# A change to a kernel

A Trainium2 kernel in raw Bass. Each change is traced through the code before it is run; then its result is given, and at the end why.

## The inputs

From the reference program:

~~~python
D_MODEL = 2048
BATCH = 1
SEQ = 256
DEPTH = 2
MIX_WIDTH = D_MODEL
HEAD_DIM = 128
ATTN_WIDTH = MIX_WIDTH // 2
N_HEADS = ATTN_WIDTH // HEAD_DIM
POOL_WIDTH = MIX_WIDTH - ATTN_WIDTH
POOL_WINDOWS = (2, 4, 8, 16)
N_POOL_GROUPS = len(POOL_WINDOWS)
POOL_GROUP = POOL_WIDTH // N_POOL_GROUPS
IN_WIDTH = 3 * ATTN_WIDTH + POOL_WIDTH
DILATED_CONFIGS = ((128, 1), (512, 4), (2048, 16))
Q_BLOCK = 64
ROPE_DIM = HEAD_DIM // 4
ROPE_THETA = 500000.0
D_FF = 4 * D_MODEL
EPS = 1e-6
NEG_BIG = -1e30
kernel_name = "hybrid_dilated_attn_multiscale_pool_encoder"
_drawn_inputs = setup_inputs
def setup_inputs(seed: int = 0) -> dict:
    key = jax.random.key(seed)
    ks = jax.random.split(key, 16)
    f32 = jnp.float32
    def gain(k, n):
        return 1.0 + 0.05 * jax.random.normal(k, (DEPTH, n), f32)
    x = jax.random.normal(ks[0], (BATCH, SEQ, D_MODEL), f32)
    positions = jnp.broadcast_to(jnp.arange(SEQ, dtype=jnp.int32), (BATCH, SEQ))
    return {
        "x": x,
        "positions": positions,
        "g_mix_pre": gain(ks[1], D_MODEL),
        "w_in": jax.random.normal(ks[2], (DEPTH, D_MODEL, IN_WIDTH), f32) * D_MODEL ** -0.5,
        "g_attn_out": gain(ks[3], ATTN_WIDTH),
        "w_pool": jax.random.normal(ks[4], (DEPTH, N_POOL_GROUPS, POOL_GROUP, POOL_GROUP), f32) * POOL_GROUP ** -0.5,
        "pool_scale": 1.0 + 0.1 * jax.random.normal(ks[5], (DEPTH, POOL_WIDTH), f32),
        "g_pool_out": gain(ks[6], POOL_WIDTH),
        "w_out": jax.random.normal(ks[7], (DEPTH, MIX_WIDTH, D_MODEL), f32) * MIX_WIDTH ** -0.5,
        "g_mix_post": gain(ks[8], D_MODEL),
        "g_ffn_pre": gain(ks[9], D_MODEL),
        "w_up": jax.random.normal(ks[10], (DEPTH, D_MODEL, D_FF), f32) * D_MODEL ** -0.5,
        "w_down": jax.random.normal(ks[11], (DEPTH, D_FF, D_MODEL), f32) * D_FF ** -0.5,
        "g_ffn_post": gain(ks[12], D_MODEL),
    }
def setup_inputs(seed=0):
    import zlib
    import numpy as np
    out = dict(_drawn_inputs(seed))
    spreads = {}
    factors = {}
    for name, (base, spread) in spreads.items():
        noise = np.random.default_rng([zlib.crc32(name.encode()), seed]).standard_normal(out[name].shape)
        drawn = base * np.exp(spread * noise) if base else spread * noise
        out[name] = __import__('jax').numpy.asarray(drawn.astype(out[name].dtype))
    for name, factor in factors.items():
        out[name] = (out[name] * factor).astype(out[name].dtype)
    return out
~~~

## The kernel

This version passes the check below. Parts that the changes do not touch are left out, as marked.

~~~python
import numpy as np
import concourse.bass as bass
from concourse import mybir
F32 = mybir.dt.float32
F32R = mybir.dt.float32r
I32 = mybir.dt.int32
ALU = mybir.AluOpType
ACT = mybir.ActivationFunctionType
AX = mybir.AxisListType
P = 128
D = 2048
SEQ = 256
DEPTH = 2
T = SEQ // P
# ... lines 15 to 23 left out
CH = 512
# ... lines 25 to 28 left out
CHUNKS = D // CH
HU_B1 = 2 * UNITS_A
HU_B2 = HU_B1 + CHUNKS
HU_F = HU_B2 + CHUNKS
# ... lines 33 to 48 left out
RS_X1, RS_P, RS_A, RS_POST1, RS_X2, RS_POST2 = 0, 2, 3, 4, 6, 8
RS_LAYER = 10
COL_X1, COL_P, COL_A, COL_POST1, COL_X2, COL_POST2 = 0, 2, 4, 6, 8, 10
G_MIX, G_FFN, G_ATTN, G_POOL, G_SCALE, G_LAYER = 0, 16, 32, 40, 48, 56
# ... lines 53 to 56 left out
def post_order(h, t, c):
    return (mix_order(t, c) - (mix_order(t, c) > 5)) if h else min(ff_order(t, c), 6)
POST_LAYER = 14
POST_SLOT = {(1, 0, 3): 0, (1, 1, 2): 1, (1, 1, 3): 0, (0, 0, 3): 0, (0, 1, 3): 1}
# ... lines 61 to 64 left out
XG_SLOTS = 2
T_INIT = POST_LAYER // 2
# ... lines 67 to 69 left out
def build(nc, x_in, positions, g_mix_pre, w_in, g_attn_out, w_pool, pool_scale, g_pool_out,
# ... lines 71 to 87 left out
    h_hi, h_lo = h_both[:, :, 0, :], h_both[:, :, 1, :]
# ... lines 89 to 107 left out
    acc = at("acc", [P, T, D], F32, r_acc)
# ... lines 109 to 125 left out
    xg = at("xg", [P, XG_SLOTS, CH], F32, r_xg)
# ... lines 127 to 132 left out
    gains_d = own("gains_d", [P, 2, DEPTH + 1, KT])
    gains_half = own("gains_half", [P, 3, DEPTH + 1, KT // 2])
    gain = own("gain", [P, G_LAYER])
# ... lines 136 to 141 left out
    rstd = own("rstd", [P, 12])
# ... lines 143 to 156 left out
    t_bank = [nc.alloc_psum_tensor(f"t_bank{n}", [P, CH], F32) for n in range(2)]
    o_bank = nc.alloc_psum_tensor("o_bank", [P, CH], F32)
    ssa_bank = nc.alloc_psum_tensor("ssa_bank", [P, CH], F32)
    sem = nc.alloc_semaphore
    gains_loaded, others_loaded, pos_loaded = (sem("gains_loaded"), sem("others_loaded"),
                                               sem("pos_loaded"))
    ones_made, warm_done = sem("ones_made"), sem("warm_done")
    x_loaded = [sem(f"x_loaded{n}") for n in range(2 * CHUNKS)]
    raw_loaded = [sem(f"raw_loaded{p}") for p in range(RAW)]
    raw_used, h_f_ready = sem("raw_used"), sem("h_f_ready")
    pool_w_loaded = sem("pool_w_loaded")
    post_row_loaded = sem("post_row_loaded")
    stored = sem("stored")
    hi_made, lo_made, w_used = sem("hi_made"), sem("lo_made"), sem("w_used")
    acc_done = sem("acc_done")
    acc_free = [sem(f"acc_free{t}") for t in range(T)]
    tb_done = [sem(f"tb_done{n}") for n in range(2)]
    tb_free = [sem(f"tb_free{n}") for n in range(2)]
    x_ready, xg_ready = sem("x_ready"), sem("xg_ready")
    st_hi, st_lo = sem("st_hi"), sem("st_lo")
    h_hi_made, h_lo_made = sem("h_hi_made"), sem("h_lo_made")
# ... lines 178 to 183 stand in the diff
    ident_made, table_step, count_ready, bias_ready = (sem("ident_made"), sem("table_step"),
                                                      sem("count_ready"), sem("bias_ready"))
    angle_ready, rope_table_ready = sem("angle_ready"), sem("rope_table_ready")
    row_done, row_ready = sem("row_done"), sem("row_ready")
    pooled_made, pooled_hi_made = sem("pooled_made"), sem("pooled_hi_made")
    wp_hi_made = sem("wp_hi_made")
    u_step, pooled_ready, y_done = sem("u_step"), sem("pooled_ready"), sem("y_done")
    y_squared, y_hi_made, y_lo_made = sem("y_squared"), sem("y_hi_made"), sem("y_lo_made")
    y_summed, ssy_done = sem("y_summed"), sem("ssy_done")
    rope_step = sem("rope_step")
    qk_hi_made = sem("qk_hi_made")
    s_done, score_ready, max_ready = sem("s_done"), sem("score_ready"), sem("max_ready")
    exp_done, rden_ready, prob_ready = sem("exp_done"), sem("rden_ready"), sem("prob_ready")
    o_done, o_squared, o_summed = sem("o_done"), sem("o_squared"), sem("o_summed")
    ssa_done = sem("ssa_done")
    def h_cols(t):
        return slice(t * P, (t + 1) * P)
    def c_cols(c):
        return slice(c * CH, (c + 1) * CH)
# ... lines 203 to 209 left out
    def f_out(dst, u, t):
        return dst[:, ld(u * 4, 4), h_cols(t)]
    def f_part(dst, u, b):
        return dst[:, ld(u * 4 + 2 * b, 2), :]
    def h_pair(l, h, i):
        return 2 * (l * 16 + h * 8 + i)
# ... lines 216 to 220 left out
    with nc.Block() as block:
        @block.sync
        def _(sp):
            x_rows = x_in[0].rearrange("(t p) d -> t p d", p=P)
            def load_x(t, c):
                sp.dma_start(x[:, t, c_cols(c)], x_rows[t][:, c_cols(c)]
                             ).then_inc(x_loaded[t * CHUNKS + c], 16)
            def load_half(w, l, row, col, hu, which=range(PAIRS)):
                for p in which:
                    sp.wait_ge(lo_made, hu * PAIRS + p + 1)
                    src = w[ld(l, 1), ld(row + p * 2 * P, 2 * P), ld(col, CH)]
# ... lines 232 to 234 left out
            def load_unit(w, l, row, col, hu):
                load_half(w, l, row, col, hu)
                load_half(w, l, row + HALF_W, col, hu + 1)
# ... lines 238 to 260 left out
            for g in (g_ffn_pre, g_attn_out, g_pool_out, pool_scale):
                n = DEPTH * g.shape[1] // P
# ... lines 263 to 268 left out
            for l in range(DEPTH):
# ... lines 270 to 274 left out
                sp.wait_ge(post_ready, T_INIT + l * POST_LAYER)
# ... lines 276 to 291 left out
                sp.wait_ge(post_ready, T_INIT + l * POST_LAYER + POST_LAYER // 2)
# ... lines 293 to 296 left out
            for t in range(T):
                for c in range(CHUNKS):
                    sp.wait_ge(x_ready, 16 * DEPTH + t * CHUNKS + c + 1)
                    sp.dma_start(out_rows[t][:, c_cols(c)], x[:, t, c_cols(c)]).then_inc(stored, 16)
            sp.wait_ge(stored, 16 * T * CHUNKS)
        @block.tensor
        def _(pe):
            def pair(t, p, hu, half, hi, lo, k0, bank, first, last, result):
# ... lines 305 to 310 left out
                for k in range(2):
                    kt = k0 + 2 * p + k
                    xh, xl = hi[:, kt, h_cols(t)], lo[:, kt, h_cols(t)]
                    wh = in_turn(w_hi[:, slot, c_cols(k)])
                    wl = in_turn(w_lo[:, slot, c_cols(k)])
# ... lines 316 to 322 left out
            def unit(hu, result, hi, lo, before=None, tokens_first=False):
                for n in range(4):
                    t, half = (n // 2, n % 2) if tokens_first else (n % 2, n // 2)
                    for p in range(PAIRS):
                        if before is not None:
                            before(n, p)
                        pair(t, p, hu + half, half, hi, lo, 8 * half, acc_bank[t],
                             half == 0, half == 1, result)
            def turned_unit(hu, result, before=None):
                for n in range(4):
# ... lines 333 to 335 left out
                    for p in range(PAIRS):
# ... lines 337 to 342 left out
                        for m, k, col in places:
                            x_both = h_both[:, 2 * slot + k, :, :]
                            pe.matmul(acc_pair[b][:, m, :], w_hi[:, slot, col:col + P],
                                      x_both.rearrange("p s (a n) -> p s n a", a=2),
                                      start=(slot, k) == (0, 0), stop=False)
                        for m, k, col in places:
                            x_hi = h_both[:, 2 * slot + k, 0, :]
                            mm = pe.matmul(acc_pair[b][:, m, 0:SEQ], w_lo[:, slot, col:col + P],
# ... lines 351 to 356 left out
            def h_turns(l, h, which):
                for i in which:
                    t, c = i // CHUNKS, i % CHUNKS
                    pe.wait_ge(x_ready, l * 16 + 8 * h + i + 1)
                    if i >= 2:
                        pe.wait_ge(h_lo_made, h_pair(l, h, i - 1))
                    for j in range(4):
                        tr = pe.transpose(t_bank[i % 2][:, h_cols(j)],
# ... lines 365 to 367 left out
            def h_first_unit(l, h):
                def before(n, p):
# ... lines 370 to 373 left out
                    pe.wait_ge(h_lo_made, h_pair(l, h, 2 * n + p // 2) + p % 2 + 1)
# ... lines 375 to 378 left out
            def idle_turns(n):
                for j in range(n):
                    pe.transpose(o_bank[:, h_cols(j % 4)], ident[:, :], ident[:, :])
# ... lines 382 to 386 left out
            def x_turn(t, c):
# ... lines 388 to 390 left out
                elif c > 1:
                    pe.wait_ge(h_lo_made, 2 * (2 * (c - 1) + t) + 2)
                for j in range(4):
                    tr = pe.transpose(t_bank[t][:, h_cols(j)],
# ... lines 395 to 400 left out
            def first_slot(t, k):
                mm = pe.matmul(acc_bank[t][:, :], h_f[:, t, k, :], in_turn(raw[:, 0, c_cols(k)]),
# ... lines 403 to 405 left out
            def first_pair(t, s):
                half, p = s // PAIRS, s % PAIRS
                pe.wait_ge(h_lo_made, 2 * (2 * (s // 2) + t) + s % 2 + 1)
                pair(t, p, half, half, h_hi, h_lo, 8 * half, acc_bank[t], False, s == RING - 1, 0)
# ... lines 410 to 434 left out
            for l in range(DEPTH):
# ... lines 436 to 438 left out
                if l > 0:
                    unit(hu0, a0, h_hi, h_lo, h_first_unit(l, 0), True)
                def spread_rstd(n, p):
                    if (n, p) == (0, 2):
                        pe.wait_ge(rstd_ready, T + l * RS_LAYER + RS_X1 + T)
                        for t in range(T):
                            mm = pe.matmul(o_bank[:, h_cols(t)],
                                           rstd[:, COL_X1 + t:COL_X1 + t + 1].to_broadcast([P, P]),
# ... lines 447 to 450 left out
                with pe.Fori(3, 6) as u:
                    unit(hu0 + u * 2, a0 + u, h_hi, h_lo)
                def pool_out(g):
# ... lines 454 to 456 left out
                    for m in range(2):
                        for ct in range(2):
                            out_m = s_bank[g % 2][:, m * SEQ:(m + 1) * SEQ]
                            wh, wl = (part[:, 2 * g + ct, m * P:(m + 1) * P] for part in (wp_hi, wp_lo))
                            ph, pl = (in_turn(part[:, 2 * g + ct, :]) for part in (pooled_hi, pooled_lo))
# ... lines 462 to 473 left out
                def turn_qk(c):
                    if c == 0:
                        pe.wait_ge(rope_step, l * 12 + 12)
                    for e in range(2):
# ... lines 478 to 480 left out
                        for n, first_unit in enumerate((2, 4)):
                            for t in range(T):
                                tr = pe.transpose(
                                    t_bank[e][:, n * SEQ + t * P:n * SEQ + (t + 1) * P],
                                    proj[:, first_unit + h // 4, t, h_cols(h % 4)], ident[:, :])
                        tr.then_inc(tb_done[e], 1)
                def scores(c):
                    for e in range(2):
# ... lines 489 to 493 left out
                        for t in range(T):
                            out_t = s_bank[e][:, t * SEQ:(t + 1) * SEQ]
                            qh, ql = qk_hi[:, e, h_cols(t)], qk_lo[:, e, h_cols(t)]
                            kh, kl = (in_turn(part[:, e, SEQ:2 * SEQ]) for part in (qk_hi, qk_lo))
# ... lines 498 to 501 left out
                def turn_probs(c):
                    for e in range(2):
                        pe.wait_ge(prob_ready, l * HEADS + 2 * c + e + 1)
                        pe.wait_ge(tb_free[e], l * 8 + 2 * c + 1)
                        for kt in range(T):
                            for t in range(T):
                                tr = pe.transpose(
                                    t_bank[e][:, kt * SEQ + t * P:kt * SEQ + (t + 1) * P],
# ... lines 510 to 512 left out
                def mix_values(c):
# ... lines 514 to 519 left out
                    for e in range(2):
                        h = 2 * c + e
                        pe.wait_ge(tb_free[e], l * 8 + 2 * c + 2)
                        for kt in range(T):
                            mm = pe.matmul(o_bank[:, e * SEQ:(e + 1) * SEQ],
                                           proj[:, 6 + h // 4, kt, h_cols(h % 4)],
# ... lines 526 to 541 left out
                unit(hu0 + 12, a0 + 6, h_hi, h_lo, with_v0)
                unit(hu0 + 14, a0 + 7, h_hi, h_lo, with_v1)
# ... lines 544 to 581 left out
                def turn_f(t):
                    pe.wait_ge(f_ready, l * 32 + t + 1)
                    for j in range(4):
                        tr = pe.transpose(t_bank[t][:, h_cols(j)], act_f[:, t, h_cols(j)],
                                          ident[:, :])
                    tr.then_inc(tb_done[t], 1)
                def group(g, first, last):
                    hu = hu0 + HU_F + g * HU_GROUP
                    r = a0 + ACC_F + g * (2 * CHUNKS)
                    if first:
# ... lines 592 to 596 left out
                        unit(hu, r, h_hi, h_lo, up_first, True)
# ... lines 598 to 608 left out
                    def down_last(n, p):
                        if (n, p) in ((2, 3), (3, 2), (3, 3)) and l < DEPTH - 1:
# ... lines 611 to 621 left out
        def _(act):
# ... lines 623 to 627 left out
            def h_hi_pair(bank, g, dst):
                for n in range(2):
                    for j in (2 * n, 2 * n + 1):
                        hi = act.mul(dst[:, j, :], bank[:, h_cols(j)],
                                     gain[:, g + j:g + j + 1])
                    hi.then_inc(h_hi_made, 1)
            def stationary_hi(i, dst, slot, k):
                act.wait_ge(xg_ready, i + 1)
                act.copy(dst, xg[:, slot, :].rearrange("p (k n) -> p k n", k=k)).then_inc(st_hi, 1)
            def h_chunks(l, h, which):
                for i in which:
                    t, c = i // CHUNKS, i % CHUNKS
                    act.wait_ge(tb_done[i % 2], l * TB_LAYER + (0, TB_H2)[h] + i // 2 + 1)
                    h_hi_pair(t_bank[i % 2], (G_MIX, G_FFN)[h] + 4 * c,
                              h_hi[:, 4 * c:4 * c + 4, h_cols(t)])
            def h_squares(l, h, t, which=range(CHUNKS)):
                for c in which:
                    i = t * CHUNKS + c
                    if l or h:
                        act.wait_ge(x_ready, l * 16 + 8 * h + i + 1)
# ... lines 648 to 651 left out
                    act.activation(junk[:, :], x[:, t, c_cols(c)], ACT.Square,
# ... lines 653 to 660 left out
            def h_first_unit(l, h, hu):
                split_hi(hu + 1, 1, (1, 2, 3))
                h_chunks(l, h, (4, 5))
# ... lines 664 to 667 left out
                h_chunks(l, h, (6, 7))
                if not h:
                    h_squares(l, h, 0, (2, 3))
            def take_proj(l, u, t):
                act.wait_ge(rstd_ready, T + l * RS_LAYER + RS_X1 + t + 1)
                result_stands(act, t, l * ACC_LAYER + u, l * HU_LAYER + u * 2 + 1)
                act.mul(halves(proj_out(u, t)), put_back(acc_bank[t]), rstd[:, COL_X1 + t:COL_X1 + t + 1]
# ... lines 675 to 679 left out
            def h_first(t):
                act.wait_ge(h_f_ready, t + 1)
                act.copy(h_hi[:, 0:4, h_cols(t)], h_f[:, t, :, :]).then_inc(h_hi_made, 2)
            def h_chunk(t, c):
                act.wait_ge(tb_done[t], c + 1)
                h_hi_pair(t_bank[t], G_MIX + 4 * c, h_hi[:, 4 * c:4 * c + 4, h_cols(t)])
# ... lines 686 to 713 left out
            for l in range(DEPTH):
# ... lines 715 to 754 left out
                def y_parts(g):
# ... lines 756 to 758 left out
                    for m in range(2):
                        col = G_SCALE + 2 * g + m
                        sq = act.activation(y_sq[:, g % 2, m * SEQ:(m + 1) * SEQ],
                                            s_bank[g % 2][:, m * SEQ:(m + 1) * SEQ], ACT.Square,
                                            scale=gain[:, col:col + 1])
                    sq.then_inc(y_squared, 1)
                    for m in range(2):
                        col = G_POOL + 2 * g + m
                        hi = act.mul(f_hi[:, 8 + 2 * g + m, :],
                                     s_bank[g % 2][:, m * SEQ:(m + 1) * SEQ], gain[:, col:col + 1])
# ... lines 769 to 777 left out
                def take_qk(c):
                    for e in range(2):
                        act.wait_ge(tb_done[e], l * TB_LAYER + TB_QK + 2 * c + 1)
                        act.copy(qk_hi[:, e, :], t_bank[e][:, :]).then_inc(qk_hi_made, 1)
# ... lines 782 to 796 left out
                def take_probs_t(c):
                    for e in range(2):
                        act.wait_ge(tb_done[e], l * TB_LAYER + TB_QK + 2 * c + 2)
                        act.copy(probs_t[:, e, :, :],
                                 t_bank[e][:, :].rearrange("p (k n) -> p k n", k=2)
                                 ).then_inc(tb_free[e], 1)
                def take_mix(t, c):
                    act.wait_ge(rstd_ready, T + l * RS_LAYER + RS_P + 1)
                    result_stands(act, t, a0 + ACC_B1 + c, hu0 + HU_B1 + c)
                    act.mul(halves(acc[:, t, c_cols(c)]), put_back(acc_bank[t]),
                            rstd[:, COL_P + t:COL_P + t + 1]).then_inc(acc_free[t], 1)
# ... lines 808 to 826 left out
                def post_square(base, n, result, t, c):
                    act.wait_ge(acc_free[t], 1 + result + 1)
                    act.wait_ge(sq_done, l * SQ_LAYER + base + n)
                    act.activation(junk[:, :], acc[:, t, ld(c * CH, CH)], ACT.Square,
# ... lines 831 to 839 left out
                hu_f = hu0 + HU_F
                mix_square(0, 2)
                mix_square(0, 3)
                split_hi(hu_f, 0, (0, 1, 2))
                act.wait_ge(gain_ready, 4 + 2 * l)
                h_chunks(l, 1, (0, 1))
                mix_square(1, 2)
                split_hi(hu_f, 0, (3,))
                h_chunks(l, 1, (2, 3))
                mix_square(1, 3)
                split_hi(hu_f + 1, 1, (0,))
                def f_chunk_hi(t):
                    act.wait_ge(tb_done[t], l * TB_LAYER + TB_F + 1)
                    act.copy(f_out(f_hi, 0, t), t_bank[t][:, :].rearrange("p (k n) -> p k n", k=4)
# ... lines 854 to 864 left out
                def group(g, first, last):
# ... lines 866 to 894 left out
                    if l < DEPTH - 1:
                        split_hi(hu + HU_GROUP, 0, (0, 1, 2))
                        act.wait_ge(gain_ready, 4 + 2 * l + 2)
                        h_chunks(l + 1, 0, (0, 1))
                        split_hi(hu + HU_GROUP, 0, (3,))
                        h_chunks(l + 1, 0, (2,))
                    post_square(SQ_F, 2 * c + 1, r + c, 1, c)
                    if l < DEPTH - 1:
                        split_hi(hu + HU_GROUP + 1, 1, (0,))
                        h_chunks(l + 1, 0, (3,))
# ... lines 905 to 910 left out
        def _(dve):
            def split_lo(hu, half, which=range(PAIRS)):
                for p in which:
                    dve.wait_ge(hi_made, hu * PAIRS + p + 1)
                    slot = half * PAIRS + p
                    dve.tensor_tensor(w_lo[:, slot, :], raw[:, p, :],
                                      w_hi[:, slot, :].bitcast(F32), ALU.subtract
                                      ).then_inc(lo_made, 1)
            def scaled(i, slot, bank, g, k):
                dve.wait_ge(st_lo, i + 1)
                dve.tensor_tensor(
                    xg[:, slot, :].rearrange("p (k n) -> p k n", k=k),
                    bank[:, :].rearrange("p (k n) -> p k n", k=k),
                    gain[:, g:g + k, None].to_broadcast([P, k, CH // k]), ALU.mult
                    ).then_inc(xg_ready, 1)
            def mean(col, src):
                dve.tensor_scalar(src, src, 1.0 / D, EPS, ALU.mult, ALU.add,
                                  accum_out=mean_sq[:, col:col + 1]).then_inc(mean_ready, 1)
            def add_posts(l, h, which):
                for i in which:
                    t, c = i // CHUNKS, i % CHUNKS
                    col = (COL_POST2, COL_POST1)[h] + t
                    dve.wait_ge(rstd_ready, l * RS_LAYER + h * (RS_POST1 + T) + t + 1)
                    part = acc[:, t, c_cols(c)]
                    if (h, t, c) in POST_SLOT:
                        part = xg[:, POST_SLOT[h, t, c], :]
                    if (t, c) == (0, CHUNKS - 1):
                        dve.wait_ge(last_ready, l * LAST_LAYER + h)
                    elif (l, i) == (DEPTH, 2 * CHUNKS - 1):
                        dve.wait_ge(last_ready, l * LAST_LAYER + 1)
                    else:
                        dve.wait_ge(post_ready, l * POST_LAYER + h * T_INIT
                                    + post_order(h, t, c) + 1)
                    dve.scalar_tensor_tensor(x[:, t, c_cols(c)], part,
                                             rstd[:, col:col + 1], x[:, t, c_cols(c)],
                                             ALU.mult, ALU.add).then_inc(x_ready, 1)
            def last_gain(l, h, t, result):
                c = CHUNKS - 1
                dve.wait_ge(post_row_loaded, l * 32 + 16 * (2 - h))
# ... lines 950 to 968 stand in the diff
                        dve.wait_ge(x_ready, l * 16 + CHUNKS + c + 1)
                    else:
                        dve.wait_ge(x_loaded[CHUNKS + c], 16)
                    if l or c > 1:
                        dve.wait_ge(x_squared, l * CHUNKS + c - 1)
                    part = x[:, 1, c_cols(c)]
                    dve.scalar_tensor_tensor(xg[:, c % 2, :], part, 1.0, part, ALU.mult, ALU.mult,
                                             accum_out=ss_x[:, 1, c:c + 1]).then_inc(x_squared, 1)
            def mean_x(l, h, t):
                if h or t == 0:
                    dve.wait_ge(sq_done, l * SQ_LAYER + (0, SQ_H2)[h] + 4 + 4 * t)
                else:
                    dve.wait_ge(x_squared, (l + 1) * CHUNKS)
# ... lines 982 to 991 stand in the diff
                split_lo(hu + 1, 1, (2, 3))
                if late:
                    add_posts(l, h, (6, 7))
                h_chunks(l, h, range(4, 8))
                if not h:
                    mean_x(l, h, 0)
            dve.sem_inc(lo_made, RAW)
            dve.memset(ones[:, :], 1.0).then_inc(ones_made, 1)
            dve.memset(rstd[:, :], 1.0).then_inc(setup_done, 1)
            dve.memset(gains_d[:, :, DEPTH, :], 0.0).then_inc(setup_done, 1)
            dve.memset(gains_half[:, :, DEPTH, :], 0.0).then_inc(setup_done, 1)
            dve.wait_ge(gains_turned, 1)
            dve.tensor_copy(gain[:, G_MIX:G_MIX + KT], s_bank[0][:, 0:KT]).then_inc(gain_ready, 1)
            dve.tensor_copy(gains_d[:, 0, 0:DEPTH, :],
                            s_bank[0][:, 0:2 * KT].rearrange("p (l k) -> p l k", l=DEPTH)
                            ).then_inc(gains_ready, 1)
            dve.wait_ge(gain_ready, 1)
            def h_first(t):
                dve.wait_ge(tb_done[t], 1)
                dve.tensor_tensor(h_f[:, t, :, :],
                                  t_bank[t][:, :].rearrange("p (k n) -> p k n", k=4),
                                  gain[:, G_MIX:G_MIX + 4, None].to_broadcast([P, 4, P]), ALU.mult
                                  ).then_inc(h_f_ready, 1)
            def h_first_lo(t):
                dve.wait_ge(h_hi_made, 2 * t + 2)
                dve.tensor_tensor(h_lo[:, 0:4, h_cols(t)], h_f[:, t, :, :],
                                  h_hi[:, 0:4, h_cols(t)].bitcast(F32), ALU.subtract
                                  ).then_inc(h_lo_made, 2)
            def h_chunk(t, c):
                for n in range(2):
                    dve.wait_ge(h_hi_made, 2 * (2 * c + t) + 2)
                    for j in (2 * n, 2 * n + 1):
                        g = G_MIX + 4 * c + j
                        lo = dve.scalar_tensor_tensor(
                            h_lo[:, 4 * c + j, h_cols(t)], t_bank[t][:, h_cols(j)],
                            gain[:, g:g + 1], h_hi[:, 4 * c + j, h_cols(t)].bitcast(F32),
                            ALU.mult, ALU.subtract)
                    lo.then_inc(h_lo_made, 1)
# ... lines 1030 to 1058 left out
            dve.sem_inc(x_ready, 2 * CHUNKS)
            def other_gains():
                dve.wait_ge(gains_turned, 2)
                half = KT // 2
                for at_col, n, src in ((G_FFN, KT, 0), (G_ATTN, half, 2 * KT)):
                    dve.tensor_copy(gain[:, at_col:at_col + n], ssa_bank[:, src:src + n]
                                    ).then_inc(gain_ready, 1)
                dve.tensor_copy(gains_d[:, 1, 0:DEPTH, :],
                                ssa_bank[:, 0:2 * KT].rearrange("p (l k) -> p l k", l=DEPTH)
                                ).then_inc(gains_ready, 1)
                def half_rows(n):
                    return ssa_bank[:, (2 + n) * KT:(3 + n) * KT].rearrange("p (l k) -> p l k", l=DEPTH)
                for n in (0, 2):
                    dve.tensor_copy(gains_half[:, n, 0:DEPTH, :], half_rows(n)).then_inc(gains_ready, 1)
                dve.wait_ge(gains_ready, 4)
                dve.tensor_tensor(gains_half[:, 1, 0:DEPTH, :], half_rows(1),
                                  gains_half[:, 2, 0:DEPTH, :], ALU.mult).then_inc(gains_ready, 1)
                dve.wait_ge(gains_ready, 5)
                dve.tensor_copy(gain[:, G_POOL:G_LAYER].rearrange("p (y k) -> p y k", y=2),
# ... lines 1078 to 1080 left out
            for l in range(DEPTH):
# ... lines 1082 to 1103 left out
                def turned_u(pos, b):
                    g = 2 * (pos - 1) + b
                    result_stands(dve, b, a0 + pos, hu0 + 2 * pos + 1)
                    dve.tensor_reduce(u_t[:, 2 * g:2 * g + 2, EDGE:EDGE + SEQ].rearrange(
# ... lines 1108 to 1110 left out
                                      AX.X, ALU.add).then_inc(acc_free[b], 1)
                def pool_rows(g):
# ... lines 1113 to 1116 left out
                    u_do(dve.tensor_tensor(inner, inner,
                                           rstd_row[:, None, :].to_broadcast([P, 2, SEQ]), ALU.mult))
                    lo, hi, now = 0, wide_row, u
                    for n in range(g + 1):
                        near, far = ((1, 0), (1, 1), (2, 2), (4, 4))[n]
                        lo, hi = lo + near, hi - far
                        nxt = u_sum[n % 2]
                        u_do(dve.tensor_tensor(nxt[:, :, lo:hi], now[:, :, lo - near:hi - near],
                                               now[:, :, lo + far:hi + far], ALU.add))
                        now = nxt
                    part = pooled_all[:, 2 * g:2 * g + 2, :]
                    u_do(dve.tensor_tensor(part, now[:, :, EDGE:EDGE + SEQ],
                                           over_count[:, g, None, :].to_broadcast([P, 2, SEQ]),
                                           ALU.mult))
                    dve.tensor_tensor(
                        pooled[:, 2 * g:2 * g + 2, :].rearrange("p k (a n) -> p k n a", a=2),
                        part.rearrange("p k (n a) -> p k n a", a=2),
                        inner.rearrange("p k (n a) -> p k n a", a=2), ALU.subtract
                        ).then_inc(pooled_made, 1)
                def pooled_rest(g):
                    dve.wait_ge(pooled_hi_made, l * 4 + g + 1)
                    dve.tensor_tensor(pooled_lo[:, 2 * g:2 * g + 2, :], pooled[:, 2 * g:2 * g + 2, :],
                                      pooled_hi[:, 2 * g:2 * g + 2, :].bitcast(F32), ALU.subtract
                                      ).then_inc(pooled_ready, 1)
                def pool_weights_lo(g):
                    dve.wait_ge(wp_hi_made, l * 4 + g + 1)
                    dve.tensor_tensor(wp_lo[:, 2 * g:2 * g + 2, :], w_pool_s[:, 2 * g:2 * g + 2, :],
                                      wp_hi[:, 2 * g:2 * g + 2, :].bitcast(F32), ALU.subtract
# ... lines 1145 to 1166 left out
                for t in range(T):
# ... lines 1168 to 1175 left out
                    for n, (a, b) in enumerate(((x1, cs), (x2, sn), (x2, cs), (x1, sn))):
                        dve.tensor_tensor(rope_tmp[:, n], a, b, ALU.mult).then_inc(rope_step, 1)
                    dve.wait_ge(rope_step, step + 4)
                    dve.tensor_tensor(x1, rope_tmp[:, 0], rope_tmp[:, 1], ALU.subtract
                                      ).then_inc(rope_step, 1)
                    dve.tensor_tensor(x2, rope_tmp[:, 2], rope_tmp[:, 3], ALU.add
                                      ).then_inc(rope_step, 1)
                dve.wait_ge(rope_step, l * 12 + 12)
                def y_rest(g):
                    dve.wait_ge(y_hi_made, l * 4 + g + 1)
                    for m in range(2):
                        col = G_POOL + 2 * g + m
                        lo = dve.scalar_tensor_tensor(
                            f_lo[:, 8 + 2 * g + m, :], s_bank[g % 2][:, m * SEQ:(m + 1) * SEQ],
                            gain[:, col:col + 1], f_hi[:, 8 + 2 * g + m, :].bitcast(F32),
                            ALU.mult, ALU.subtract)
                    lo.then_inc(y_lo_made, 1)
                    if g == 0:
                        dve.tensor_copy(y_sum[:, :], y_sq[:, 0, :]).then_inc(y_summed, 1)
                    else:
                        dve.wait_ge(y_summed, l * 4 + g)
                        dve.tensor_tensor(y_sum[:, :], y_sum[:, :], y_sq[:, g % 2, :], ALU.add
# ... lines 1198 to 1205 left out
                dve.tensor_scalar(mean_sq[:, COL_P:COL_P + 2], ssa_bank[:, T:2 * T],
                                  1.0 / HALF_W, EPS, ALU.mult, ALU.add).then_inc(mean_ready, 1)
                def qk_rest(c):
                    for e in range(2):
                        dve.wait_ge(qk_hi_made, l * HEADS + 2 * c + e + 1)
                        dve.tensor_tensor(qk_lo[:, e, :], t_bank[e][:, :],
                                          qk_hi[:, e, :].bitcast(F32), ALU.subtract
                                          ).then_inc(tb_free[e], 1)
                def masked_scores(c):
                    for e in range(2):
# ... lines 1216 to 1219 left out
                        dve.scalar_tensor_tensor(
                            probs[:, e].rearrange("p t n -> p (t n)"), s_bank[e][:, :],
                            float(P) ** -0.5, bias[:, :, :].rearrange("p t n -> p (t n)"),
                            ALU.mult, ALU.add).then_inc(score_ready, 1)
# ... lines 1224 to 1226 left out
                def normalised(c):
                    for e in range(2):
# ... lines 1229 to 1232 left out
                        dve.tensor_scalar(probs[:, e, 0, :], probs[:, e, 0, :], rden[:, h, 0:1],
                                          None, ALU.mult)
                        dve.tensor_scalar(probs[:, e, 1, :], probs[:, e, 1, :], rden[:, h, 1:2],
                                          None, ALU.mult).then_inc(prob_ready, 1)
# ... lines 1237 to 1242 left out
                for c in range(CHUNKS):
# ... lines 1244 to 1248 left out
                    else:
                        dve.wait_ge(o_summed, l * 4 + c)
                        dve.tensor_tensor(o_sqsum[:, :], o_sqsum[:, :], o_sq[:, :], ALU.add
# ... lines 1252 to 1261 left out
                def mixed(t, c):
                    result_stands(dve, t, a0 + ACC_B2 + c, hu0 + HU_B2 + c)
                    dst = halves(acc[:, t, c_cols(c)])
                    dve.scalar_tensor_tensor(dst, put_back((acc_bank, s_bank)[c % 2][t]),
                                             rstd[:, COL_A + t:COL_A + t + 1],
                                             dst, ALU.mult, ALU.add
                                             ).then_inc(acc_free[t], 1)
                def mean_post(base, n, col, t):
                    dve.wait_ge(sq_done, l * SQ_LAYER + base + n + 1)
                    mean(col + t, ss_post[:, t, :])
                dve.wait_ge(ssa_done, l + 1)
                dve.tensor_scalar(mean_sq[:, COL_A:COL_A + 2], ssa_bank[:, 0:2],
                                  1.0 / HALF_W, EPS, ALU.mult, ALU.add).then_inc(mean_ready, 1)
                dve.wait_ge(rstd_ready, T + l * RS_LAYER + RS_A + 1)
# ... lines 1276 to 1280 left out
                mixed(1, 1)
                hu_f = hu0 + HU_F
                mixed(0, 2)
                mixed(0, 3)
                dve.wait_ge(st_lo, xg0 + XG_LAYER + XG_SLOTS)
                last_gain(l, 1, 0, a0 + ACC_B2 + 3)
                mean_post(SQ_B2, mix_order(0, 3), COL_POST1, 0)
                add_posts(l, 1, range(4))
                mixed(1, 2)
                h_chunks(l, 1, (0, 1))
                split_lo(hu_f, 0, (0, 1, 2))
# ... lines 1292 to 1299 stand in the diff
                                      t_bank[t][:, :].rearrange("p (k n) -> p k n", k=4),
                                      f_out(f_hi, 0, t).bitcast(F32), ALU.subtract
                                      ).then_inc(flo_made, 1)
                def turned_square(g, u, b):
                    result_stands(dve, b, a0 + ACC_F + g * 8 + u,
                                  hu0 + HU_F + g * HU_GROUP + u * 2 + 1)
                    z = act_f[:, b, :].rearrange("p (k n) -> p k n", k=2)
                    dve.tensor_reduce(act_f[:, b, :].rearrange("p (k a n) -> p k a n", k=2, a=2),
                                      acc_pair[b][:, :, :].rearrange("p k (s n a) -> p k a n s",
                                                                     s=2, a=2),
                                      AX.X, ALU.add).then_inc(acc_free[b], 1)
                    dve.wait_ge(acc_free[b], 1 + a0 + ACC_F + g * 8 + u + 1)
                    dve.scalar_tensor_tensor(z, z, 0.0, z, ALU.max, ALU.mult
                                             ).then_inc(f_ready, 1)
                def turned_lo(g, u, b):
                    dve.wait_ge(fhi_made, l * 32 + g * 8 + u * 2 + b + 1)
                    dve.tensor_tensor(f_part(f_lo, u, b),
                                      act_f[:, b, :].rearrange("p (k n) -> p k n", k=2),
                                      f_part(f_hi, u, b).bitcast(F32), ALU.subtract
                                      ).then_inc(flo_made, 1)
                def down_sum(g, c, t, first):
                    result_stands(dve, t, a0 + ACC_F + g * 8 + CHUNKS + c,
                                  hu0 + HU_F + g * HU_GROUP + 2 * CHUNKS + c * 2 + 1)
                    dst = halves(acc[:, t, ld(c * CH, CH)])
                    over_mean = rstd[:, COL_X2 + t:COL_X2 + t + 1]
                    if first:
                        dve.tensor_scalar(dst, put_back(acc_bank[t]), over_mean, None, ALU.mult
                                          ).then_inc(acc_free[t], 1)
                    else:
                        dve.scalar_tensor_tensor(dst, put_back(acc_bank[t]), over_mean, dst,
                                                 ALU.mult, ALU.add).then_inc(acc_free[t], 1)
                def group(g, first, last):
# ... lines 1332 to 1354 left out
                    if first:
                        dve.wait_ge(rstd_ready, T + l * RS_LAYER + RS_X2 + T)
# ... lines 1357 to 1365 left out
                    for src, at_col in ((gains_d, G_MIX), (gains_half, G_ATTN)):
                        n = src.shape[1] * src.shape[3]
                        dve.tensor_copy(gain[:, at_col:at_col + n],
# ... lines 1369 to 1372 left out
                    mean_post(SQ_F, ff_order(0, c), COL_POST2, 0)
                    add_posts(l + 1, 0, range(4))
                    if l < DEPTH - 1:
                        dve.wait_ge(gain_ready, 4 + 2 * l + 2)
                        h_chunks(l + 1, 0, (0, 1))
                        split_lo(hu + HU_GROUP, 0)
                    down_sum(g, c, 1, first)
                    if l == DEPTH - 1:
                        last_gain(l, 0, 1, a0 + ACC_F + g * 8 + CHUNKS + c)
                    if l < DEPTH - 1:
                        h_chunks(l + 1, 0, (2,))
                    mean_post(SQ_F, ff_order(1, c), COL_POST2, 1)
                    if l < DEPTH - 1:
# ... lines 1386 to 1390 left out
            add_posts(DEPTH, 0, range(4, 8))
        @block.gpsimd
        def _(pool):
            def stationary_lo(i, hi, lo, slot, k):
                pool.wait_ge(st_hi, i + 1)
                pool.tensor_tensor(lo, xg[:, slot, :].rearrange("p (k n) -> p k n", k=k),
                                   hi.bitcast(F32), ALU.subtract).then_inc(st_lo, 1)
            def h_first_unit(l, h):
                root(l, (RS_X1, RS_X2)[h], (COL_X1, COL_X2)[h])
                root(l, (RS_X1, RS_X2)[h] + 1, (COL_X1, COL_X2)[h] + 1)
            def root(l, rs, col, n=1):
                pool.wait_ge(mean_ready, l * RS_LAYER + rs + 1)
                pool.tensor_tensor(rstd[:, col:col + n], mean_sq[:, col:col + n],
                                   minus_one[:, :] if col in (COL_X2, COL_X2 + 1)
                                   else minus_half[:, 0:n], ALU.pow).then_inc(rstd_ready, 1)
            def post_gain(l, h, t, c):
                pool.wait_ge(sq_done, l * SQ_LAYER + (SQ_F, SQ_B2)[h]
                             + (ff_order, mix_order)[h](t, c) + 1)
# ... lines 1409 to 1414 stand in the diff
                                   post_row[:, c_cols(c)], ALU.mult).then_inc(post_ready, 1)
            pool.sem_inc(st_lo, XG_SLOTS)
            pool.sem_inc(rstd_ready, T)
            pool.sem_inc(post_ready, T_INIT)
            pool.memset(ident[:, :], 0.0).then_inc(ident_made, 1)
            pool.memset(minus_half[:, :], -0.5).then_inc(table_step, 1)
            pool.memset(minus_one[:, :], -1.0).then_inc(table_step, 1)
            pool.wait_ge(ident_made, 1)
            pool.affine_select(ident[:, :], ident[:, :], [[-1, P]], ALU.not_equal, 1.0, base=0,
                               channel_multiplier=1).then_inc(ident_made, 1)
            pool.wait_ge(table_step, 2)
# ... lines 1426 to 1430 left out
            def rope_tables():
# ... lines 1432 to 1440 left out
                for t in range(T):
                    step(pool.tensor_scalar(rt[2][:, t, :], freq[:, :], pos_f[:, t:t + 1], None,
                                            ALU.mult))
                step(pool.memset(turns, 0.0))
                for unit in (2.0 ** 20, 2.0 ** 9):
                    step(pool.tensor_scalar(q, r, 1.0 / unit, None, ALU.mult))
                    step(pool.tensor_copy(p1, q))
                    step(pool.tensor_scalar(p2, p1, unit, None, ALU.mult))
                    step(pool.tensor_tensor(r, r, p2, ALU.subtract))
                    whole = unit / (2 * np.pi)
                    part = whole - round(whole)
                    c1 = trunc_bits(part, 12)
                    c2 = trunc_bits(part - c1, 12)
                    c3 = part - c1 - c2
                    step(pool.tensor_scalar(p2, p1, c1, None, ALU.mult))
                    step(pool.tensor_copy(q, p2))
                    step(pool.tensor_copy(ang, q))
                    step(pool.tensor_tensor(p2, p2, ang, ALU.subtract))
                    step(pool.tensor_tensor(turns, turns, p2, ALU.add))
                    for part in (c2, c3):
                        step(pool.tensor_scalar(p2, p1, float(part), None, ALU.mult))
                        step(pool.tensor_tensor(turns, turns, p2, ALU.add))
                step(pool.tensor_scalar(p1, r, float(1 / (2 * np.pi)), None, ALU.mult))
                step(pool.tensor_tensor(p1, p1, turns, ALU.add))
# ... lines 1465 to 1468 left out
                for part in (c1, c2, 2 * np.pi - c1 - c2):
                    step(pool.tensor_scalar(p2, p1, float(part), None, ALU.mult))
                    step(pool.tensor_tensor(r, r, p2, ALU.subtract))
                step(pool.tensor_scalar(p2, turns, float(2 * np.pi), None, ALU.mult))
                step(pool.tensor_tensor(r, r, p2, ALU.add))
# ... lines 1474 to 1476 left out
                step(pool.tensor_tensor(p1, p1, p2, ALU.subtract))
                pool.tensor_scalar(theta_c, p1, -1.0, float(np.pi / 2), ALU.mult, ALU.add
                                   ).then_inc(angle_ready, 1)
            def bias_table():
# ... lines 1481 to 1487 left out
                step(pool.tensor_tensor(c, c, m, ALU.mult))
                for dilation in (4, 16):
                    step(pool.tensor_scalar(tmp_i[:, :, :], d, 1.0 / dilation,
                                            -(dilation - 1) / (2.0 * dilation), ALU.mult, ALU.add))
                    step(pool.tensor_copy(m, tmp_i[:, :, :]))
                    step(pool.tensor_scalar(m, m, float(dilation), None, ALU.mult))
                    step(pool.tensor_tensor(m, d, m, ALU.subtract))
                    step(pool.tensor_scalar(m, m, 0.0, None, ALU.is_equal))
                    step(pool.tensor_tensor(c, c, m, ALU.add))
                step(pool.tensor_scalar(b, c, 0.0, NEG_BIG, ALU.is_equal, ALU.mult))
                for n in (2, 3):
                    step(pool.tensor_scalar(m, c, float(n), float(np.log(n)), ALU.is_equal,
                                            ALU.mult))
                    step(pool.tensor_tensor(b, b, m, ALU.add))
# ... lines 1502 to 1512 left out
            for l in range(DEPTH):
# ... lines 1514 to 1519 left out
                    bias_table()
                root(l, RS_P, COL_P, 2)
                for c in range(CHUNKS):
                    stationary_lo(xg0 + XG_O + c, f_hi[:, 2 * c:2 * c + 2, :],
                                  f_lo[:, 2 * c:2 * c + 2, :], c % 2, 2)
                root(l, RS_A, COL_A, 2)
                pool.wait_ge(post_row_loaded, l * 32 + 16)
                for t, c in ((0, 0), (0, 1), (1, 0), (1, 1), (0, 2)):
                    post_gain(l, 1, t, c)
                root(l, RS_POST1, COL_POST1)
                side_gain(1, 1, 2, l * ACC_LAYER + ACC_B2 + 2)
# ... lines 1531 to 1536 stand in the diff
                    for t in range(T):
                        post_gain(l, 0, t, c)
                root(l, RS_POST2, COL_POST2)
# ... lines 1540 to 1545 stand in the diff
    import concourse.bacc as bacc
    from concourse.bass_utils import run_bass_kernel_spmd
    nc = bacc.Bacc("TRN2", target_bir_lowering=False, num_devices=1, dynamic_dma_scratch_size=1024)
    arrays, args = {}, []
    for name in _INS:
        a = np.ascontiguousarray(inputs[name])
        arrays[f"in_{name}"] = a
        args.append(nc.dram_tensor(f"in_{name}", a.shape, mybir.dt.from_np(a.dtype),
                                   kind="ExternalInput").ap())
    out = nc.dram_tensor("out", (1, SEQ, D), F32, kind="ExternalOutput").ap()
    build(nc, *args, out)
    r = run_bass_kernel_spmd(nc, [arrays], core_ids=[0])
    return r.results[0]["out"]
~~~

## The check

Each version is built for the chip and then run in the instruction-level simulator with its race detector on. The run must end, and the outputs must be finite and agree with the reference within bounds. A version can fail by a data race, a semaphore race, a deadlock, NaN or inf, wrong values, a read of memory that it has not written, or a refusal by the build. The simulator fills memory that was never written with NaN and refuses most reads of bytes that still belong to an earlier tile.

## Change 1, to the kernel above

~~~diff
--- before.py
+++ after.py
@@ -178,6 +178,7 @@
     sq_done, mean_ready, rstd_ready = sem("sq_done"), sem("mean_ready"), sem("rstd_ready")
     x_squared = sem("x_squared")
     post_ready, last_ready = sem("post_ready"), sem("last_ready")
+    part_scaled = sem("part_scaled")
     f_ready, fhi_made, flo_made = sem("f_ready"), sem("fhi_made"), sem("flo_made")
     setup_done, gains_turned, gains_ready, gain_ready = (sem("setup_done"), sem("gains_turned"),
                                                          sem("gains_ready"), sem("gain_ready"))
@@ -950,19 +951,21 @@
                 dve.wait_ge(acc_free[t], 1 + result + 1)
                 dve.tensor_tensor(xg[:, POST_SLOT[h, t, c], :], acc[:, t, c_cols(c)],
                                   post_row[:, c_cols(c)], ALU.mult).then_inc(last_ready, 1)
+            def h_chunk_half(l, h, i, n):
+                t, c = i // CHUNKS, i % CHUNKS
+                g = (G_MIX, G_FFN)[h] + 4 * c
+                dve.wait_ge(h_hi_made, h_pair(l, h, i) + 2)
+                for j in (2 * n, 2 * n + 1):
+                    lo = dve.scalar_tensor_tensor(
+                        h_lo[:, 4 * c + j, h_cols(t)], t_bank[i % 2][:, h_cols(j)],
+                        gain[:, g + j:g + j + 1],
+                        h_hi[:, 4 * c + j, h_cols(t)].bitcast(F32),
+                        ALU.mult, ALU.subtract)
+                lo.then_inc(h_lo_made, 1)
             def h_chunks(l, h, which):
                 for i in which:
-                    t, c = i // CHUNKS, i % CHUNKS
-                    g = (G_MIX, G_FFN)[h] + 4 * c
                     for n in range(2):
-                        dve.wait_ge(h_hi_made, h_pair(l, h, i) + 2)
-                        for j in (2 * n, 2 * n + 1):
-                            lo = dve.scalar_tensor_tensor(
-                                h_lo[:, 4 * c + j, h_cols(t)], t_bank[i % 2][:, h_cols(j)],
-                                gain[:, g + j:g + j + 1],
-                                h_hi[:, 4 * c + j, h_cols(t)].bitcast(F32),
-                                ALU.mult, ALU.subtract)
-                        lo.then_inc(h_lo_made, 1)
+                        h_chunk_half(l, h, i, n)
             def squares(l, which):
                 for c in which:
                     if l:
@@ -982,10 +985,10 @@
                 mean((COL_X1, COL_X2)[h] + t, ss_x[:, t, :])
             def h_first_unit(l, h, hu, late=True):
                 if late and h:
-                    split_lo(hu + 1, 1, (1,))
-                    add_posts(l, h, (4, 5))
+                    dve.wait_ge(x_ready, l * 16 + 8 * h + 5)
+                    add_posts(l, h, (5,))
                 elif late:
-                    add_posts(l, h, (4,))
+                    dve.wait_ge(x_ready, l * 16 + 8 * h + 5)
                     split_lo(hu + 1, 1, (1,))
                     h_chunks(l, h, (3,))
                     add_posts(l, h, (5,))
@@ -1292,8 +1295,11 @@
                 mixed(1, 3)
                 split_lo(hu_f, 0, (3,))
                 mean_post(SQ_B2, mix_order(1, 3), COL_POST1, 1)
-                h_chunks(l, 1, (2, 3))
+                h_chunks(l, 1, (2,))
                 split_lo(hu_f + 1, 1, (0,))
+                h_chunk_half(l, 1, 3, 0)
+                split_lo(hu_f + 1, 1, (1,))
+                h_chunk_half(l, 1, 3, 1)
                 def f_chunk_lo(t):
                     dve.wait_ge(fhi_made, l * 32 + t + 1)
                     dve.tensor_tensor(f_out(f_lo, 0, t),
@@ -1409,6 +1415,20 @@
                 part = acc[:, t, c_cols(c)]
                 pool.tensor_tensor(part, part, post_row[:, c_cols(c)], ALU.mult
                                    ).then_inc(post_ready, 1)
+            def add_post(l, h, i):
+                t, c = i // CHUNKS, i % CHUNKS
+                col = (COL_POST2, COL_POST1)[h] + t
+                pool.wait_ge(rstd_ready, l * RS_LAYER + h * (RS_POST1 + T) + t + 1)
+                part = acc[:, t, c_cols(c)]
+                if (h, t, c) in POST_SLOT:
+                    part = xg[:, POST_SLOT[h, t, c], :]
+                pool.wait_ge(post_ready, l * POST_LAYER + h * T_INIT + post_order(h, t, c) + 1)
+                pool.wait_ge(x_ready, l * 16 + 8 * h + i)
+                pool.tensor_scalar(part, part, rstd[:, col:col + 1], None, ALU.mult
+                                   ).then_inc(part_scaled, 1)
+                pool.wait_ge(part_scaled, 2 * l + h)
+                pool.tensor_tensor(x[:, t, c_cols(c)], part, x[:, t, c_cols(c)], ALU.add
+                                   ).then_inc(x_ready, 1)
             def side_gain(h, t, c, result):
                 pool.wait_ge(acc_free[t], 1 + result + 1)
                 pool.tensor_tensor(xg[:, POST_SLOT[h, t, c], :], acc[:, t, c_cols(c)],
@@ -1531,6 +1551,7 @@
                 pool.wait_ge(x_ready, l * 16 + 8 + CHUNKS)
                 side_gain(1, 1, 3, l * ACC_LAYER + ACC_B2 + 3)
                 root(l, RS_POST1 + 1, COL_POST1 + 1)
+                add_post(l, 1, 4)
                 h_first_unit(l, 1)
                 pool.wait_ge(post_row_loaded, l * 32 + 32)
                 for c in range(CHUNKS - 1):
@@ -1540,6 +1561,8 @@
                 if l < DEPTH - 1:
                     side_gain(0, 1, CHUNKS - 1, (l + 1) * ACC_LAYER - 1)
                 root(l, RS_POST2 + 1, COL_POST2 + 1)
+                if l < DEPTH - 1:
+                    add_post(l + 1, 0, 4)
 _INS = ("x", "positions", "g_mix_pre", "w_in", "g_attn_out", "w_pool", "pool_scale", "g_pool_out",
         "w_out", "g_mix_post", "g_ffn_pre", "w_up", "w_down", "g_ffn_post")
 def kernel(**inputs):
~~~

### Trace

1. Hunks in order.
- New semaphore `part_scaled`.
- DVE: the body of `h_chunks` moves into `h_chunk_half(l, h, i, n)`. It touches `h_lo`, `t_bank[i % 2]`, `h_hi_made` and `h_lo_made`.
- DVE `h_first_unit`: for h=1, `split_lo(hu + 1, 1, (1,))` and post 4 go. For h=0, post 4 goes. Both now wait `x_ready >= l*16 + 8h + 5`.
- DVE before the FFN: chunk 3 is cut into halves with `split_lo(hu_f + 1, 1, (1,))` between them.
- Pool: new `add_post`, touching `acc`, `rstd`, `x`, `part_scaled`, `x_ready`.
- Pool: calls `add_post(l, 1, 4)` and, for l=0, `add_post(l + 1, 0, 4)`.

2. `h_chunk_half`. For i=2, `h_chunks(l, 1, (2,))` runs n=0 and n=1 with the same wait `h_pair + 2`, columns j = 0,1 then 2,3, and one increment each. Chunk 3 increments twice as well, in the same order on the same engine. `h_lo_made` therefore meets the same values. `lo` is assigned before `lo.then_inc`. Nothing is renamed wrongly.

3. Is each chunk added to x exactly once? For (l=0, h=1), DVE adds 0..3, Pool 4, DVE 5, then 6 and 7. For (1,0), DVE adds `range(4)`, Pool makes the call guarded by l=0, then DVE adds 5, 6, 7. For (1,1) the first pattern repeats. For the final (2,0), DVE adds `range(4)` and `range(4, 8)`, and Pool's call is skipped since l=1 is not below DEPTH-1=1. Each chunk has one adder.

4. Values of `x_ready`, which now has two producers. DVE starts it with `sem_inc(x_ready, 8)`.
- (0,1): DVE takes it to 12. Pool waits 0+8+4=12 and makes 13. DVE waits 8+5=13 and makes 14.
- (1,0): Pool waits 16+4=20 and makes 21. DVE waits 21.
- (1,1): Pool waits 28 and makes 29. DVE waits 29.
- (2,0): DVE alone, 32 to 40.

Could DVE's increment for post 5 meet a wait meant for Pool's? No: DVE holds at 13 first, and Pool holds at 12. Increments of the two engines alternate under waits, so each value has one author. PE's `l * 16 + 8 * h + i + 1` for i=4 is 13, exactly Pool's increment.

5. `part_scaled`. Calls come as (0,1), (1,0), (1,1), and the waits are 2l+h = 1, 2, 3. Each call increments once, before its own wait. This also gives the completion wait between two consecutive Pool instructions on the same bytes; the Trainium skill's GPSIMD page says queue order alone is not a barrier between Q7 cores.

6. Operands of `add_post`. `(1,1,0)` and `(0,1,0)` are not in `POST_SLOT`, so `part` is `acc[:, 1, 0:512]`.
- Gain applied: for h=1, (1,0) is the third entry of the `post_gain` list. `mix_order` is left out; an order of 2 gives 7+2+1=10, which fits `T_INIT`=7 plus three increments. For h=0 the loop makes (0,0) then (1,0), so 14+0+1+1=16 fits 7+7+2. Pool has in any case issued those gains earlier, and the wait confirms completion.
- rstd: for (0,1), 0+6+1+1=8. The count is initial 2, X1 2, P 1, A 1, POST1 2, giving 8, the call just above. For (1,0), 10+0+2=12 = 2+RS_POST2 8+2. Column COL_POST1+1 or COL_POST2+1 is the one just rooted.
- Legality: all operands are SBUF fp32, `[P, 512]` with a `[P, 1]` scalar. Pool already runs `tensor_scalar` with a pointer scalar and `tensor_tensor`. PSUM is not touched.

7. Does Pool read x safely at (0,1)? `x[:, 1, 0:512]` was filled by a DMA. DVE waits `x_loaded[CHUNKS + c]` in `squares` or in the setup path, and its later x_ready increments carry that to Pool through value 12. The earlier readers are PE's transposes and the squares for the first norm. DVE's adds 0..3 follow `mixed` results, which depend on projections computed from those transposes and their rstd. At (1,0) the earlier writer is Pool itself. Its increment 13 lies under the waited 20, and the readers for the FFN norm precede the down projection.

8. Can something overwrite or read `acc[:, 1, 0:512]` while Pool scales it in place? Its square by ACT is behind the `sq_done` wait in `post_gain`. After (0,1), the next writer is `down_sum` on DVE, which follows DVE's wait for 13. After (1,0), later writers such as `take_mix` wait for `RS_P`, and even `take_proj` at t=0 needs the X1 mean. DVE issues that mean at the end of `h_first_unit`, after its wait for 21. Both paths pass through Pool's final increment, so a region sharing these addresses is covered on that path too.

9. Does the new order on DVE make a cycle? `split_lo(hu_f + 1, 1, (1,))` waits for ACT's `hi_made`. ACT's printed order is h_chunks(2,3), mix_square(1,3), `split_hi(hu_f + 1, 1, (0,))`, then `split_hi(hu + 1, 1, (1, 2, 3))` in its first unit, ahead of h_chunks(4,5). ACT's chunk 3 needs PE turn 3, which waits `h_lo_made` at `h_pair(l, h, 2)`: chunks 0 and 1 only, done before. Raw pair 1 of hu_f+1 needs lo of hu_f pair 1, done in `(0, 1, 2)`. The previous occupants of weight half 1 are of the finished B2 units. The body of `split_hi` and the head of ACT's `group` are left out; no printed line there waits on chunk 3's second half.

10. Does PE's t_bank reuse hold? Turn 5 writes `t_bank[1]` after `h_lo_made >= h_pair(l, h, 4)`, which counts both halves of chunk 3. Turn 4 uses bank 0 and needs chunk 2. The half delayed behind the split therefore keeps its bank. `lo_made` increments still run pair 0, 1, then (2,3), so SP's ring waits see the same order.

11. Can DVE's wait for 13 or 21 block for ever? Pool needs `mean_ready` from `mean_post(..., 1)`, issued by DVE earlier in both places. `side_gain(1,1,3)` needs `mixed(1,3)` and x_ready 12; `side_gain(0,1,3)` needs `down_sum(g, c, 1, first)`. All stand before DVE's wait. Pool's roots for X2 come after `add_post`, and DVE's mean for them comes after its wait. The chain is open-ended, with no loop.

12. Values: scale then add is the same sum as the fused form, in fp32. The riskiest new access is Pool's write of `x` and `acc` beside DVE. It is closed by `pool.wait_ge(x_ready, l * 16 + 8 * h + i)` on one side and `dve.wait_ge(x_ready, l * 16 + 8 * h + 5)` on the other. No fault was found; the remaining doubt is in the lines left out around ACT's splits. The forecast is a pass.

Verdict before the run: it passes the check (chance of passing: 89 in 100).

### Result

The version passed the check.

## Why change 1 passed

A near version was refused by the build:

~~~text
ValueError: I-12954: Engine Pool is invalid for TensorScalarPtr instruction. Must be DVE. A scalar_tensor_tensor runs only on the Vector engine (DVE), and the compiler refuses the program. Use nc.vector.scalar_tensor_tensor
  line 1576, in kernel: build(nc, *args, out)
  line 1397, in build: @block.gpsimd
  line 1551, in _: add_post(l, 1, 4)
  line 1426, in add_post: pool.scalar_tensor_tensor(x[:, t, c_cols(c)], part, rstd[:, col:col + 1],
~~~

From that version to this one:

~~~diff
--- before.py
+++ after.py
@@ -179,4 +179,5 @@
     x_squared = sem("x_squared")
     post_ready, last_ready = sem("post_ready"), sem("last_ready")
+    part_scaled = sem("part_scaled")
     f_ready, fhi_made, flo_made = sem("f_ready"), sem("fhi_made"), sem("flo_made")
     setup_done, gains_turned, gains_ready, gain_ready = (sem("setup_done"), sem("gains_turned"),
@@ -1424,7 +1425,9 @@
                 pool.wait_ge(post_ready, l * POST_LAYER + h * T_INIT + post_order(h, t, c) + 1)
                 pool.wait_ge(x_ready, l * 16 + 8 * h + i)
-                pool.scalar_tensor_tensor(x[:, t, c_cols(c)], part, rstd[:, col:col + 1],
-                                          x[:, t, c_cols(c)], ALU.mult, ALU.add
-                                          ).then_inc(x_ready, 1)
+                pool.tensor_scalar(part, part, rstd[:, col:col + 1], None, ALU.mult
+                                   ).then_inc(part_scaled, 1)
+                pool.wait_ge(part_scaled, 2 * l + h)
+                pool.tensor_tensor(x[:, t, c_cols(c)], part, x[:, t, c_cols(c)], ALU.add
+                                   ).then_inc(x_ready, 1)
             def side_gain(h, t, c, result):
                 pool.wait_ge(acc_free[t], 1 + result + 1)
~~~

The easiest break was the engine move itself. The near version gave Pool one fused call, `pool.scalar_tensor_tensor(x[:, t, c_cols(c)], part, rstd[:, col:col + 1], ...)`. The build refused it: `Engine Pool is invalid for TensorScalarPtr instruction. Must be DVE.` That rule comes from the message.

The differing lines replace the call with `pool.tensor_scalar(part, part, rstd[:, col:col + 1], None, ALU.mult)` and a `pool.tensor_tensor(..., ALU.add)`. The passing kernel's `rope_tables` already has a Pool `tensor_scalar` with a `[P, 1]` scalar, `pos_f[:, t:t + 1]`.

The split creates a dependency of one Pool instruction on another through `part`. It is closed by `.then_inc(part_scaled, 1)` and `pool.wait_ge(part_scaled, 2 * l + h)`, with values 1, 2, 3 for the calls (0,1), (1,0), (1,1). No version without that wait was run.

Between engines, `pool.wait_ge(x_ready, l * 16 + 8 * h + i)` holds Pool at 12, 20, 28, and DVE waits for 13, 21, 29 before post 5. So each `x_ready` value has one producer. The simulator pass confirms this for the checker only; no run on a chip is shown.

The trace in hindsight. The forecast was right. Step 6 decided it: all operands are SBUF fp32, and Pool already runs both instruction forms. Steps 4 and 5 recount correctly: `x_ready` 12/13, 20/21, 28/29 and `part_scaled` 1, 2, 3. Step 6 rested on the left-out `mix_order`, with an assumed order of 2, and on the left-out `ff_order`, with an assumed order of 1. Step 8 argued about buffers sharing addresses without the layout lines. Step 9 rested on the left-out body of `split_hi` and the head of ACT's `group`. The pass settles these doubts for the checker: no deadlock from the split between the halves of chunk 3, and no race on `acc` or `x`.

To carry over. When a fused DVE operation moves to Pool, check that Pool accepts that instruction form; if it is split in two, check that the second waits for the first's completion and that, for each wait on a semaphore now incremented by both engines, every increment that the wait does not count is ordered after the wait or after the increments that it counts.
